# Hybrid layer: gated recurrence, windowed attention, adaptive norms and FFN

A Trainium2 kernel in Tile, and a series of changes to it. Each change is traced through the code, then its result is given.

The kernel computes one layer over 256 rows of width 2048. Weights stream in items of up to 1024 columns: `step` loads items ahead, ScalarE copies each into an F32R part `hi`, VectorE forms the remainder `lo`, and `mm3` accumulates three matmuls per product in PSUM. Between items, Python generators in `posts` and in `Side` objects emit the other work, chosen by a model `clock` and by the slot counters `used` and `room`. `Halves` brings the adaptive-norm weights in through four `araw` slots and some of the 23 `b4` slots; `ada_cols` reduces them into `modc`, from which `modulated` builds `h_hi` and `h_lo`. Tile supplies the semaphores, so an emitted reader waits for the writer emitted before it.

## The inputs

The reference program's inputs, by name, type and shape:

~~~text
x: float32 [1, 256, 2048]
c: float32 [1, 2048]
ada_w: float32 [1, 2048, 12288]
ada_b: float32 [1, 12288]
norm1_g: float32 [1, 2048]
w_in: float32 [1, 2048, 11264]
b_in: float32 [1, 11264]
conv_w: float32 [1, 4, 2048]
conv_b: float32 [1, 2048]
lru_wa: float32 [1, 16, 128, 128]
lru_ba: float32 [1, 2048]
lru_wx: float32 [1, 16, 128, 128]
lru_bx: float32 [1, 2048]
lru_lambda: float32 [1, 2048]
sinks: float32 [1, 16]
w_lru_out: float32 [1, 2048, 2048]
w_attn_out: float32 [1, 2048, 2048]
w_o: float32 [1, 2048, 2048]
norm2_g: float32 [1, 2048]
w_ffn_in: float32 [1, 2048, 11264]
w_ffn_out: float32 [1, 5632, 2048]
final_g: float32 [2048]
~~~

## The kernel

This version passes the check below.

~~~python
import math
from contextlib import ExitStack
import concourse.bass as bass
import concourse.tile as tile
from concourse import mybir
from concourse.masks import make_identity
from concourse._compat import with_exitstack
F32 = mybir.dt.float32
F32R = mybir.dt.float32r
AF = mybir.ActivationFunctionType
ALU = mybir.AluOpType
AX = mybir.AxisListType
PSUM = bass.MemoryType.PSUM
P = 128
D = 2048
S = 256
NK = D // P
HID = 5632
NH = HID // P
EPS = 1e-6
NEG = -1.0e30
QK = 128 ** -0.5
CH = 1024
V_C, V_N1, V_N2 = 0, 16, 32
V_BIN = 48
V_CW = V_BIN + 88
V_CB = V_CW + 64
V_BA, V_BX, V_LAM = V_CB + 16, V_CB + 32, V_CB + 48
V_ADA = V_CB + 64
V_SINK = V_ADA + 96
NV = V_SINK + 16
SL_U, SL_LG, SL_Q, SL_K, SL_V, SL_GL, SL_GA = 0, 4, 8, 12, 13, 14, 18
ADA_T = (0, 1, 2, 3, 4)
PIECES = ((0, 3), (3, 7), (7, 11), (11, 16))
AHEAD, N_HI, N_LO, N_ADA, N_B4 = 6, 4, 3, 4, 23
AHEAD_T = 4.0
SLACK, LATE, T_START = 2.5, 1.5, (32.0, 38.0)
N_SPARE, N_WARM, N_FIRST = 3, 6, 12
N_K = 1
T_PE, T_DVE, T_ACT, T_DMA = 2.62 / 1024, 1.13 / 1024, 0.95 / 1024, 1.46 / 1024
@with_exitstack
def hybrid_layer(
    ctx: ExitStack, tc, vecs, x_t, c_row, ada_k, ada_t, ada_g, w_in, bv_row, lru_w, w_lru, w_att, w_o,
    w_f1, w_f2a, w_f2b, w_f2c, fg_row, out,
):
    nc = tc.nc
    ctx.enter_context(tc.manual_schedule())
    const = ctx.enter_context(tc.tile_pool(name="const", bufs=1))
    wp = ctx.enter_context(tc.tile_pool(name="wp", bufs=1))
    hp = ctx.enter_context(tc.tile_pool(name="hp", bufs=2))
    bp = ctx.enter_context(tc.tile_pool(name="bp", bufs=N_B4))
    ap_ = ctx.enter_context(tc.tile_pool(name="ap", bufs=1))
    sp = ctx.enter_context(tc.tile_pool(name="sp", bufs=2))
    ps_w = ctx.enter_context(tc.tile_pool(name="ps_w", bufs=4, space=PSUM))
    ps_m = ctx.enter_context(tc.tile_pool(name="ps_m", bufs=4, space=PSUM))
    dp = ctx.enter_context(tc.tile_pool(name="dp", bufs=1, space=bass.MemoryType.DRAM))
    used = {"b4": 0, "m": 0}
    room = {"b4": N_B4 - 1, "m": 4}
    def free(b4=0, m=0):
        used["b4"] -= b4
        used["m"] -= m
    def b4(name, dt=F32, shape=(4, S)):
        used["b4"] += 1
        return bp.tile([P, *shape], dt, tag="b4", name=name)
    def wtile(name):
        return ps_w.tile([P, 2, S], F32, tag="w", name=name)
    def mtile(name):
        used["m"] += 1
        return ps_m.tile([P, 512], F32, tag="m", name=name)
    def f32(ap):
        return ap.bitcast(F32)
    def rows(t):
        return slice(t * P, (t + 1) * P)
    c_ = [b4(f"c{i}", F32, (CH,)) for i in range(2)]
    for i in range(2):
        nc.sync.dma_start(c_[i][0:1, :], c_row[:, i * CH:(i + 1) * CH])
    vec = const.tile([P, NV], F32, name="vec")
    nc.sync.dma_start(vec, vecs)
    def load_x(name):
        ts = []
        for q in range(4):
            t = b4(f"{name}{q}")
            nc.sync.dma_start(t, x_t[:, 4 * q:4 * q + 4, :])
            ts.append(t)
        return ts
    xT = load_x("xT")
    ones = const.tile([P, P], F32, name="ones")
    nc.vector.memset(ones, 1.0)
    def warm(n):
        ps = mtile("warm")
        for _ in range(n):
            nc.tensor.matmul(ps[:, 0:P], lhsT=ones, rhs=ones, start=True, stop=True)
        free(m=1)
    warm(N_WARM)
    cact = const.tile([P, NK], F32, name="cact")
    nc.scalar.activation(cact, vec[:, V_C:V_C + NK], AF.Silu)
    crow = ap_.tile([P, D], F32, tag="pal", name="crow")
    sqx = []
    def square(q):
        sqx.append(b4(f"sqx{q}"))
        nc.scalar.activation(sqx[q], xT[q], AF.Square)
        if q > 0:
            nc.vector.tensor_tensor(sqx[0], sqx[0], sqx[q], op=ALU.add)
    for i in range(4):
        ps = mtile(f"c_ps{i}")
        nc.tensor.matmul(
            ps, lhsT=ones[0:1, :], rhs=c_[i // 2][0:1, (i % 2) * 512:(i % 2 + 1) * 512], start=True, stop=True
        )
        nc.scalar.activation(crow[:, i * 512:(i + 1) * 512], ps, AF.Silu)
        for q in ((0, 1), (2,), (3,), ())[i]:
            square(q)
    for n in (2, 1):
        nc.vector.tensor_tensor(sqx[0][:, 0:n, :], sqx[0][:, 0:n, :], sqx[0][:, n:2 * n, :], op=ALU.add)
    free(b4=2, m=4)
    ident = const.tile([P, P], F32, name="ident")
    make_identity(nc, ident)
    mask = const.tile([P, 256], F32, name="mask")
    nc.vector.memset(mask, 0.0)
    nc.gpsimd.affine_select(
        out=mask[:, 0:P], in_=mask[:, 0:P], compare_op=ALU.is_gt, fill=NEG, base=0,
        pattern=[[1, P]], channel_multiplier=-1,
    )
    nc.gpsimd.affine_select(
        out=mask[:, P:256], in_=mask[:, P:256], compare_op=ALU.is_ge, fill=NEG, base=0,
        pattern=[[-1, P]], channel_multiplier=1,
    )
    eps_t = const.tile([P, 1], F32, name="eps_t")
    nc.vector.memset(eps_t, EPS)
    clock = {"pe": 0.0, "dve": 0.0, "act": 0.0, "dma": 0.0}
    def charge(dve=0.0, act=0.0):
        clock["dve"] = max(clock["dve"], clock["pe"]) + dve
        clock["act"] = max(clock["act"], clock["pe"]) + act
    def load_time(cols):
        clock["dma"] = max(clock["dma"], clock["pe"]) + cols * T_DMA
        return clock["dma"] + 2
    posts = []
    streams = []
    sides = []
    def run_posts():
        for g in list(posts):
            try:
                charge(*next(g))
            except StopIteration:
                posts.remove(g)
    class Side:
        def __init__(self, gen, most=1):
            self.gen, self.most = gen, most
            self.cost = next(gen)
        def fits(self):
            c = self.cost
            return all(n == 0 or used[k] + n <= room[k] for k, n in zip(("b4", "m"), c[2:4])) and (len(c) < 5 or c[4]())
        def advance(self, force=False):
            if self.cost is None or not (force or self.fits()):
                return False
            charge(*self.cost[:2])
            self.cost = next(self.gen, None)
            return True
        def finish_to(self, there):
            while not there():
                assert self.advance(True)
        def finish(self, meanwhile):
            while self.cost is not None:
                if not self.advance():
                    clock["pe"] += 1
                    meanwhile()
    def run_sides(end):
        for s in sides:
            for _ in range(s.most):
                if s.cost is None:
                    break
                if max(clock["dve"], clock["pe"]) + s.cost[0] > end + SLACK:
                    if s.fits():
                        return
                    break
                if max(clock["act"], clock["pe"]) + s.cost[1] > end + SLACK or not s.advance():
                    break
    items = []
    live = {}
    at = {"load": 0, "hi": 0, "lo": 0}
    def do_load(i):
        src, cols = items[i][0], items[i][1]
        raw = wp.tile([P, CH], F32, tag="raw", name=f"raw{i}", bufs=AHEAD - 1)
        nc.sync.dma_start(raw[:, :cols], src)
        live[i] = [raw, None, None, load_time(cols)]
    def do_hi(i):
        cols, keep = items[i][1], items[i][4]
        if keep:
            hi = b4(f"hi{i}", F32R, (CH,))
        else:
            hi = wp.tile([P, CH], F32R, tag="hi", name=f"hi{i}", bufs=N_HI)
        nc.scalar.copy(hi[:, :cols], live[i][0][:, :cols])
        clock["act"] = max(clock["act"], live[i][3])
        charge(0, cols * T_ACT)
        live[i][1], live[i][3] = hi, clock["act"]
    def do_lo(i):
        cols, keep = items[i][1], items[i][4]
        if keep:
            lo = b4(f"lo{i}", F32R, (CH,))
        else:
            lo = wp.tile([P, CH], F32R, tag="lo", name=f"lo{i}", bufs=N_LO)
        raw, hi = live[i][0], live[i][1]
        nc.vector.tensor_tensor(lo[:, :cols], raw[:, :cols], f32(hi[:, :cols]), op=ALU.subtract)
        clock["dve"] = max(clock["dve"], live[i][3])
        charge(cols * T_DVE, 0)
        live[i][2], live[i][3] = lo, clock["dve"]
        live[i][0] = None
    def upto(what, fn, n):
        while at[what] < min(n, len(items)):
            fn(at[what])
            at[what] += 1
    def step(i):
        _, cols, mm, post, _, weight = items[i]
        run_posts()
        upto("load", do_load, i + AHEAD)
        upto("hi", do_hi, i + N_HI)
        upto("lo", do_lo, i + N_LO)
        for h in streams:
            h.fetch()
        _, hi, lo, t = live.pop(i)
        clock["pe"] = max(clock["pe"], t)
        end = clock["pe"] + cols * T_PE * weight
        mm(hi, lo)
        run_sides(end)
        clock["pe"] = end
        if post is not None:
            posts.append(post())
    def mm3(ps, l, r, start, stop):
        (lh, ll), (rh, rl) = l, r
        nc.tensor.matmul(ps, lhsT=lh, rhs=rh, start=start, stop=False, skip_group_check=True)
        nc.tensor.matmul(ps, lhsT=lh, rhs=rl, start=False, stop=False, skip_group_check=True)
        nc.tensor.matmul(ps, lhsT=ll, rhs=rh, start=False, stop=stop, skip_group_check=True)
    def add_slab(slab, name, act, k0, k1, post, in_rows=False, before=None):
        banks = []
        def products(a, b):
            def go(hi, lo):
                if a == k0:
                    if before is not None:
                        before()
                    banks.extend(wtile(f"{name}_{k0}_{i}") for i in range(2))
                for kt in range(a, b):
                    first, last = kt == k0, kt == k1 - 1
                    ah, al = act(kt)
                    c0 = (kt - a) * 512
                    if in_rows:
                        w = (hi[:, c0:c0 + 512], lo[:, c0:c0 + 512])
                        for t in range(2):
                            mm3(
                                banks[t].rearrange("p j n -> p (j n)"), (ah[:, rows(t)], al[:, rows(t)]), w, first, last
                            )
                    else:
                        for f in range(4):
                            cs = slice(c0 + f * P, c0 + (f + 1) * P)
                            mm3(
                                banks[f // 2][:, f % 2, :], (hi[:, cs], lo[:, cs]), (ah, al), first and f % 2 == 0, last
                            )
            return go
        for a in range(k0, k1, 2):
            b = min(a + 2, k1)
            items.append((
                slab[:, a * 512:b * 512], (b - a) * 512, products(a, b), (lambda: post(banks)) if b == k1 else None,
                False, 1,
            ))
    modc = const.tile([P, 6, NK], F32, name="modc")
    class Halves:
        def __init__(self, srcs):
            self.srcs, self.got, self.n, self.own = srcs, [], 0, 0
            self.spare, self.limit, self.ahead = lambda: False, len(srcs), AHEAD_T
        def fetch(self):
            while self.n < min(len(self.srcs), self.limit) and clock["dma"] < clock["pe"] + self.ahead:
                if self.own < N_ADA:
                    t = wp.tile([P, CH], F32, tag="araw", name=f"aw{self.n}", bufs=N_ADA)
                    self.own += 1
                    kind = "own"
                elif self.spare():
                    t = b4(f"aw{self.n}", F32, (CH,))
                    kind = "b4"
                else:
                    return
                nc.sync.dma_start(t, self.srcs[self.n])
                self.n += 1
                self.got.append((t, kind, load_time(CH)))
        def here(self):
            return bool(self.got) and self.got[0][2] < clock["pe"] + LATE
        def take(self):
            t, kind, _ = self.got.pop(0)
            if kind == "own":
                self.own -= 1
            else:
                free(b4=1)
            return t
    cols_done = set()
    def ada_cols(todo, halves):
        yield 0, 0
        for m, kt in todo:
            v = V_ADA + m * NK + kt
            start, dst = vec[:, v:v + 1], modc[:, m, kt:kt + 1]
            for j in range(2):
                if not halves.got:
                    halves.fetch()
                yield CH * T_DVE + 0.1, 0, 0, 0, halves.here
                r = halves.take()
                nc.vector.tensor_tensor_reduce(
                    out=r, in0=r, in1=crow[:, j * CH:(j + 1) * CH], op0=ALU.mult, op1=ALU.add, scale=1.0,
                    scalar=start, accum_out=dst,
                )
                start = dst
                halves.fetch()
            if m in (1, 4):
                g = (V_N1 if m == 1 else V_N2) + kt
                nc.vector.scalar_tensor_tensor(dst, dst, 1.0, vec[:, g:g + 1], op0=ALU.add, op1=ALU.mult)
            cols_done.add((m, kt))
    h_hi = hp.tile([P, NK, S], F32R, tag="h", name="h_hi")
    h_lo = hp.tile([P, NK, S], F32R, tag="h", name="h_lo")
    def hact(kt):
        while kt not in h_done:
            if not hmod.advance() and not ada.advance():
                clock["pe"] += 1
                halves.fetch()
        return h_hi[:, kt, :], h_lo[:, kt, :]
    normed = set()
    h_done = set()
    def x_norm(q):
        nc.vector.tensor_tensor(xT[q], xT[q], rx.unsqueeze(1).broadcast_to([P, 4, S]), op=ALU.mult)
        normed.add(q)
    def modulated():
        for kt in range(NK):
            q = kt // 4
            if q not in normed:
                yield 1.13, 0
                x_norm(q)
            yield 0, 0.9, 0, 0, lambda: {(0, kt), (1, kt)} <= cols_done
            tj = sp.tile([P, S], F32, tag="t2", name=f"hx{kt}")
            nc.scalar.activation(
                tj, xT[q][:, kt % 4, :], AF.Identity, bias=modc[:, 0, kt:kt + 1], scale=modc[:, 1, kt:kt + 1],
            )
            nc.scalar.copy(h_hi[:, kt, :], tj)
            yield 0.33, 0
            nc.vector.tensor_tensor(h_lo[:, kt, :], tj, f32(h_hi[:, kt, :]), op=ALU.subtract)
            h_done.add(kt)
        free(b4=4)
    START = [s + g for g in range(4) for s in (SL_U, SL_LG)] + [SL_K, SL_V] + list(range(SL_Q, SL_Q + 4))
    ready = set()
    acc = {}
    def start_post(i, s):
        def post(banks):
            if i == 0:
                acc[s] = b4(f"acc{s}")
            a = acc[s]
            if i > 0:
                for b in range(2):
                    a2 = a[:, 2 * b:2 * b + 2, :]
                    nc.vector.tensor_tensor(a2, banks[b], a2, op=ALU.add)
                yield 1.2, 0
            elif s == SL_V:
                for b in range(2):
                    nc.vector.tensor_tensor(
                        a[:, 2 * b:2 * b + 2, :], banks[b], bvb[0].rearrange("p (j n) -> p j n", n=S), op=ALU.add
                    )
                yield 1.2, 0
            else:
                for f in range(4):
                    v = V_BIN + 4 * s + f
                    nc.scalar.activation(a[:, f, :], banks[f // 2][:, f % 2, :], AF.Identity, bias=vec[:, v:v + 1])
                yield 0, 1.6
            if i == 0 and s == SL_V:
                free(b4=1)
            if i == len(PIECES) - 1:
                ready.add(s)
        return post
    def piece_ready(i):
        k0, k1 = PIECES[i]
        def before():
            if i == len(PIECES) - 1:
                sides[:0] = mix
                halves.spare = lambda: False
        return before
    bvb = []
    def load_bias():
        bvb.append(b4("bvb", F32, (512,)))
        nc.sync.dma_start(bvb[0], bv_row.partition_broadcast(P))
    for i, (k0, k1) in enumerate(PIECES):
        for s in START:
            add_slab(
                w_in[s], f"wi{s}", hact, k0, k1, start_post(i, s), s == SL_V,
                piece_ready(i) if s == START[0] else load_bias if (i, s) == (0, SL_K) else None,
            )
    items[1], items[2] = items[2], items[1]
    bcs = {}
    def ada_rows():
        got = Halves([ada_g[kt, :, j * CH:(j + 1) * CH] for kt in range(NK) for j in range(2)])
        yield 0, 0
        streams.append(got)
        got.fetch()
        pa = ap_.tile([P, D], F32, tag="pal", name="pa")
        for kt in range(NK):
            for j in range(2):
                yield CH * T_DVE, 0, 0, 0, got.here
                raw, p = got.take(), pa[:, j * CH:(j + 1) * CH]
                if kt == 0:
                    nc.vector.tensor_scalar(p, raw, cact[:, 0:1], None, op0=ALU.mult)
                else:
                    nc.vector.scalar_tensor_tensor(p, raw, cact[:, kt:kt + 1], p, op0=ALU.mult, op1=ALU.add)
                got.fetch()
        for c in range(4):
            yield 0.6, 0
            b = V_ADA + 5 * NK + 4 * c
            dg = sp.tile([P, 4, P], F32, tag="t2", name=f"dg{c}")
            nc.vector.tensor_tensor(
                dg, ident.unsqueeze(1).broadcast_to([P, 4, P]), vec[:, b:b + 4].unsqueeze(2).broadcast_to([P, 4, P]),
                op=ALU.mult,
            )
            yield 0, 0, 0, 1
            pb = mtile(f"pb{c}")
            cs = slice(c * 512, (c + 1) * 512)
            nc.tensor.matmul(pb, lhsT=ones, rhs=pa[:, cs], start=True, stop=False)
            nc.tensor.matmul(pb, lhsT=ones, rhs=dg.rearrange("p j n -> p (j n)"), start=False, stop=True)
            yield 0, 0.55
            nc.scalar.copy(pa[:, cs], pb)
            free(m=1)
        bcs[5] = pa
    nsp = const.tile([P, NK], F32, name="nsp")
    psp = const.tile([P, NK], F32, name="psp")
    def decay(_):
        lam = vec[:, V_LAM:V_LAM + NK]
        e_ = sp.tile([P, NK], F32, tag="sm", name="e_")
        z_ = sp.tile([P, NK], F32, tag="sm2", name="z_")
        w_ = sp.tile([P, NK], F32, tag="sm3", name="w_")
        yield 0.2, 0
        nc.vector.tensor_scalar(e_, lam, -1.0, None, op0=ALU.mult)
        nc.vector.tensor_tensor(z_, e_, lam, op=ALU.max)
        yield 0, 1.5
        nc.scalar.activation(z_, z_, AF.Exp, scale=-1.0)
        yield 1, 0
        nc.vector.tensor_scalar(w_, z_, 2.0, None, op0=ALU.add)
        nc.vector.reciprocal(w_, w_)
        nc.vector.tensor_tensor(z_, z_, w_, op=ALU.mult)
        nc.vector.tensor_tensor(w_, z_, z_, op=ALU.mult)
        nc.vector.memset(nsp, 1.0 / 19.0)
        for n in (17, 15, 13, 11, 9, 7, 5, 3, 1):
            if n in (15, 9, 3):
                yield 1, 0
            nc.vector.tensor_tensor(nsp, nsp, w_, op=ALU.mult)
            nc.vector.tensor_scalar(nsp, nsp, 1.0 / n, None, op0=ALU.add)
        yield 1, 0
        nc.vector.tensor_tensor(nsp, nsp, z_, op=ALU.mult)
        nc.vector.tensor_scalar(e_, e_, 0.0, None, op0=ALU.max)
        nc.vector.scalar_tensor_tensor(psp, nsp, 2.0, e_, op0=ALU.mult, op1=ALU.add)
        nc.vector.tensor_scalar(nsp, psp, -8.0, None, op0=ALU.mult)
        nc.vector.tensor_scalar(psp, psp, 8.0, None, op0=ALU.mult)
        ready.add("decay")
    y_hi, y_lo = {}, {}
    def lru(g):
        yield 0, 0, 4, 0, lambda: {SL_U + g, SL_LG + g, "decay"} <= ready
        u, gate = acc[SL_U + g], acc[SL_LG + g]
        lw = b4(f"lw{g}", F32, (2, 4, P))
        uc, r, ig = b4(f"uc{g}"), b4(f"r{g}"), b4(f"ig{g}")
        nc.sync.dma_start(lw, lru_w[g])
        for j in range(4):
            if j % 2 == 0:
                yield 2.4, 0
            h = 4 * g + j
            cw = lambda k: vec[:, V_CW + 16 * k + h:V_CW + 16 * k + h + 1]
            nc.vector.tensor_scalar(
                uc[:, j, :], u[:, j, :], cw(3), vec[:, V_CB + h:V_CB + h + 1], op0=ALU.mult, op1=ALU.add
            )
            for k in range(3):
                d = 3 - k
                nc.vector.scalar_tensor_tensor(
                    uc[:, j, d:], u[:, j, :S - d], cw(k), uc[:, j, d:], op0=ALU.mult, op1=ALU.add
                )
        waiting = []
        def sigmoids():
            for ps, dst, i, vb in waiting:
                for j in range(2):
                    h = 4 * g + 2 * i + j
                    nc.scalar.activation(dst[:, 2 * i + j, :], ps[:, j, :], AF.Sigmoid, bias=vec[:, vb + h:vb + h + 1])
            waiting.clear()
            free(m=2)
        for i in range(2):
            yield 0, 1.4 * i, 0, 2 * (1 - i)
            if i == 1:
                sigmoids()
            for w, dst, vb in ((0, r, V_BA), (1, ig, V_BX)):
                ps = mtile(f"lr{g}{w}{i}").rearrange("p (j n) -> p j n", n=S)
                for j in range(2):
                    nc.tensor.matmul(
                        ps[:, j, :], lhsT=lw[:, w, 2 * i + j, :], rhs=uc[:, 2 * i + j, :],
                        start=j == 0, stop=True, skip_group_check=True,
                    )
                waiting.append((ps, dst, i, vb))
        free(b4=1)
        yield 0, 1.4
        sigmoids()
        a, b2 = b4(f"a{g}"), u
        yield 1.13, 2.8
        nc.vector.tensor_tensor(ig, ig, uc, op=ALU.mult)
        for j in range(4):
            h = 4 * g + j
            if j == 2:
                yield 0, 2.5
            nc.scalar.activation(a[:, j, :], r[:, j, :], AF.Exp, scale=nsp[:, h:h + 1])
            nc.scalar.activation(r[:, j, :], r[:, j, :], AF.Tanh, scale=psp[:, h:h + 1])
        nc.scalar.activation(b2, a, AF.Square)
        yield 1.13, 0
        nc.vector.scalar_tensor_tensor(b2, b2, 1.0, r, op0=ALU.add, op1=ALU.mult)
        yield 0, 2.3
        nc.scalar.activation(b2, b2, AF.Sqrt)
        yield 1.13, 2.3
        nc.vector.tensor_tensor(ig, ig, b2, op=ALU.mult)
        nc.scalar.activation(gate, gate, AF.Gelu_apprx_tanh)
        yield 2.5, 0
        for j in range(4):
            nc.vector.tensor_tensor_scan(uc[:, j, :], a[:, j, :], ig[:, j, :], 0.0, op0=ALU.mult, op1=ALU.add)
        nc.vector.tensor_tensor(uc, uc, gate, op=ALU.mult)
        free(b4=5)
        yield 0, 1
        yh, yl = b4(f"yh{g}", F32R), b4(f"yl{g}", F32R)
        nc.scalar.copy(yh, uc)
        yield 1.13, 0
        nc.vector.tensor_tensor(yl, uc, f32(yh), op=ALU.subtract)
        free(b4=1)
        y_hi[g], y_lo[g] = yh, yl
    at_hi, at_lo = {}, {}
    def attention(g):
        yield 0, 0, 3, 0, lambda: len(y_hi) == 4
        qT, kT = acc[SL_Q + g], acc[SL_K]
        vt = acc[SL_V].rearrange("p (t a) n -> p t (a n)", t=2)
        oh, ol = b4(f"oh{g}", F32R), b4(f"ol{g}", F32R)
        sink = vec[:, V_SINK + 4 * g:V_SINK + 4 * g + 4]
        for blk in range(2):
            nkeys = P * (blk + 1)
            per = 512 // nkeys
            mk = mask[:, 256 - nkeys:]
            yield 0, 0, 0, blk + 1
            pss = []
            for i in range(4 // per):
                ps = mtile(f"s{g}{blk}{i}").rearrange("p (j n) -> p j n", n=nkeys)
                for j in range(per):
                    nc.tensor.matmul(
                        ps[:, j, :], lhsT=qT[:, i * per + j, blk * P:(blk + 1) * P], rhs=kT[:, g, :nkeys],
                        start=j == 0, stop=True, skip_group_check=True,
                    )
                pss.append(ps)
            yield 0.6 * (blk + 1), 0
            if blk == 1:
                used["b4"] -= 1
            sc = b4(f"sc{g}{blk}", F32, (4, nkeys))
            free(m=blk + 1)
            for i, ps in enumerate(pss):
                nc.vector.scalar_tensor_tensor(
                    sc[:, i * per:(i + 1) * per, :], ps, QK, mk.unsqueeze(1).broadcast_to([P, per, nkeys]),
                    op0=ALU.mult, op1=ALU.add,
                )
            mx = sp.tile([P, 4], F32, tag="mx", name=f"mx{g}{blk}")
            nm = sp.tile([P, 4], F32, tag="nm", name=f"nm{g}{blk}")
            den = sp.tile([P, 4], F32, tag="den", name=f"den{g}{blk}")
            es = sp.tile([P, 4], F32, tag="es", name=f"es{g}{blk}")
            yield 0.6 * (blk + 1) + 0.3, 0
            nc.vector.tensor_reduce(mx, sc, axis=AX.X, op=ALU.max)
            nc.vector.tensor_tensor(mx, mx, sink, op=ALU.max)
            nc.vector.tensor_scalar(nm, mx, -1.0, None, op0=ALU.mult)
            nc.vector.tensor_tensor(es, sink, mx, op=ALU.subtract)
            yield 0, 2.0 + 0.5 * blk
            nc.scalar.activation(es, es, AF.Exp)
            for j in range(4):
                nc.scalar.activation(sc[:, j, :], sc[:, j, :], AF.Exp, bias=nm[:, j:j + 1], accum_out=den[:, j:j + 1])
            yield 0.8 + 0.3 * blk, 0
            nc.vector.tensor_tensor(den, den, es, op=ALU.add)
            nc.vector.reciprocal(den, den)
            for j in range(4):
                nc.vector.tensor_scalar(sc[:, j, :], sc[:, j, :], den[:, j:j + 1], None, op0=ALU.mult)
            yield 0, 0, 0, blk + 1
            pts, pTs = [], []
            for kb in range(blk + 1):
                pt = mtile(f"pt{g}{blk}{kb}")
                for j in range(4):
                    nc.tensor.transpose(pt[:, j * P:(j + 1) * P], sc[:, j, kb * P:(kb + 1) * P], ident)
                pts.append(pt)
            yield 0, 0.55 * (blk + 1)
            for kb in range(blk + 1):
                pT = sp.tile([P, 512], F32, tag="t2", name=f"pT{g}{blk}{kb}")
                nc.scalar.copy(pT, pts[kb])
                pTs.append(pT)
            free(m=blk + 1)
            yield 0, 0, 0, 1
            po = mtile(f"o{g}{blk}")
            for kb in range(blk + 1):
                nc.tensor.matmul(po, lhsT=vt[:, kb, g * P:(g + 1) * P], rhs=pTs[kb], start=kb == 0, stop=kb == blk)
            pov = po.rearrange("p (j n) -> p j n", n=P)
            dst = slice(blk * P, (blk + 1) * P)
            yield 0, 0.55
            nc.scalar.copy(oh[:, :, dst], pov)
            yield 0.6, 0
            nc.vector.tensor_tensor(ol[:, :, dst], pov, f32(oh[:, :, dst]), op=ALU.subtract)
            free(m=1)
        free(b4=2)
        at_hi[g], at_lo[g] = oh, ol
    def mixers(todo):
        for f, g in todo:
            yield from f(g)
    gl, ga, m_hi, m_lo = {}, {}, {}, {}
    def gate_post(s, i, to):
        def post(banks):
            dst = b4(f"gate{s}")
            for f in range(4):
                b = V_BIN + 4 * s + f
                nc.scalar.activation(dst[:, f, :], banks[f // 2][:, f % 2, :], AF.Sigmoid, bias=vec[:, b:b + 1])
            to[i] = dst
            yield 0, 1.8
        return post
    def lru_post(s):
        def post(banks):
            if s == 3:
                free(b4=8)
            for i in range(2):
                a2 = gl[s][:, 2 * i:2 * i + 2, :]
                nc.vector.tensor_tensor(a2, banks[i], a2, op=ALU.mult)
            yield 1.2, 0
        return post
    def att_post(s):
        def post(banks):
            for i in range(2):
                a2 = ga[s][:, 2 * i:2 * i + 2, :]
                nc.vector.tensor_tensor(a2, banks[i], a2, op=ALU.mult)
            yield 1.2, 0
            nc.vector.tensor_tensor(ga[s], ga[s], gl[s], op=ALU.add)
            yield 1.13, 0
            mh = b4(f"mh{s}", F32R)
            nc.scalar.copy(mh, ga[s])
            yield 0, 0.95
            ml = b4(f"ml{s}", F32R)
            nc.vector.tensor_tensor(ml, ga[s], f32(mh), op=ALU.subtract)
            m_hi[s], m_lo[s] = mh, ml
            free(b4=2)
            yield 1.13, 0
        return post
    def force(g):
        return any([m.advance() for m in mix])
    def of(his, los, until=None):
        def act(kt):
            g = kt // 4
            while until is not None and g not in los:
                assert until(g), (used, [x.cost for x in mix])
            while until is None and g not in los:
                run_posts()
            return his[kt // 4][:, kt % 4, :], los[kt // 4][:, kt % 4, :]
        return act
    for i in range(4):
        add_slab(w_in[SL_GL + i], f"wgl{i}", hact, 0, NK, gate_post(SL_GL + i, i, gl))
    yact = of(y_hi, y_lo, lambda g: force(g))
    aact = of(at_hi, at_lo, lambda g: force(g))
    for s in range(4):
        add_slab(w_lru[s], f"wl{s}", yact, 0, NK, lru_post(s))
    for i in range(4):
        add_slab(w_in[SL_GA + i], f"wga{i}", hact, 0, NK, gate_post(SL_GA + i, i, ga))
    for s in range(4):
        add_slab(w_att[s], f"wa{s}", aact, 0, NK, att_post(s))
    x1d = dp.tile([S, D], F32, name="x1d")
    x1T, second = [], {}
    def o_post(s):
        def post(banks):
            if s == 0:
                x1T.extend(load_x("x1T"))
                second["fs"] = b4("fs2")
            if s == 3:
                second["banks"] = banks
                return
            yield 0, 0
            for f in range(4):
                xf = x1T[s][:, f, :]
                nc.vector.scalar_tensor_tensor(
                    xf, banks[f // 2][:, f % 2, :], modc[:, 2, 4 * s + f:4 * s + f + 1], xf,
                    op0=ALU.mult, op1=ALU.add,
                )
            yield 1.3, 0
            sq = b4(f"sq{s}")
            nc.scalar.activation(sq, x1T[s], AF.Square)
            yield 0, 0.95
            nc.vector.tensor_reduce(second["fs"][:, s, :], sq.rearrange("p k s -> p s k"), axis=AX.X, op=ALU.add)
            yield 1.14, 0
        return post
    mact = of(m_hi, m_lo)
    def x_first():
        ada.finish(halves.fetch)
    for s in range(4):
        add_slab(w_o[s], f"wo{s}", mact, 0, NK, o_post(s), before=x_first if s == 3 else None)
    def rows_of(s, t):
        pt = mtile(f"ptx{s}{t}")
        for j in range(4):
            nc.tensor.transpose(pt[:, j * P:(j + 1) * P], x1T[s][:, j, rows(t)], ident)
        return pt
    def rows_out(s, t, pt):
        xr = b4(f"xr{s}{t}", F32, (512,))
        nc.scalar.copy(xr, pt)
        nc.sync.dma_start(x1d[rows(t), s * 512:(s + 1) * 512], xr)
        free(b4=1, m=1)
    h2 = {}
    def second_norm():
        sides[:] = [ada_ffn]
        run_posts()
        while posts:
            run_posts()
        banks, fs = second["banks"], second["fs"]
        hh = h2["hi"] = hp.tile([P, NK, S], F32R, tag="h", name="h2_hi")
        hl = h2["lo"] = hp.tile([P, NK, S], F32R, tag="h", name="h2_lo")
        ps = mtile("r2_ps")[:, 0:S]
        for s in range(3):
            nc.tensor.matmul(ps, lhsT=ones, rhs=fs[:, s, :], start=s == 0, stop=False, skip_group_check=True)
        pts = [rows_of(0, 0), rows_of(0, 1)]
        sq = b4("sq3")
        for f in range(4):
            xf = x1T[3][:, f, :]
            nc.vector.scalar_tensor_tensor(
                xf, banks[f // 2][:, f % 2, :], modc[:, 2, 12 + f:13 + f], xf, op0=ALU.mult, op1=ALU.add
            )
            nc.scalar.activation(sq[:, f, :], xf, AF.Square)
        for f in range(4):
            nc.tensor.matmul(ps, lhsT=ones, rhs=sq[:, f, :], start=False, stop=f == 3, skip_group_check=True)
        r2 = b4("r2")[:, 0, :]
        nc.scalar.activation(r2, ps, AF.Sqrt, bias=eps_t, scale=1.0 / D)
        nc.vector.reciprocal(r2, r2)
        free(m=1)
        for t in range(2):
            rows_out(0, t, pts[t])
        for t in range(2):
            rows_out(1, t, rows_of(1, t))
        def scaled(p):
            for kt in (2 * p, 2 * p + 1):
                xk = x1T[kt // 4][:, kt % 4, :]
                nc.vector.scalar_tensor_tensor(xk, xk, modc[:, 4, kt:kt + 1], r2, op0=ALU.mult, op1=ALU.mult)
        def high(p):
            for kt in (2 * p, 2 * p + 1):
                nc.scalar.activation(
                    hh[:, kt, :], x1T[kt // 4][:, kt % 4, :], AF.Identity, bias=modc[:, 3, kt:kt + 1]
                )
        def low(p):
            for kt in (2 * p, 2 * p + 1):
                nc.vector.scalar_tensor_tensor(
                    hl[:, kt, :], x1T[kt // 4][:, kt % 4, :], modc[:, 3, kt:kt + 1], f32(hh[:, kt, :]),
                    op0=ALU.add, op1=ALU.subtract,
                )
        def rest():
            pts = []
            for p in range(NK // 2):
                if p < 4:
                    rows_out(2 + p // 2, p % 2, rows_of(2 + p // 2, p % 2))
                for stage, ahead in ((low, 1), (scaled, 3), (high, 2)):
                    if p + ahead < NK // 2:
                        stage(p + ahead)
                yield 1.33, 1.4
        scaled(0)
        high(0)
        low(0)
        scaled(1)
        high(1)
        scaled(2)
        charge(3.5, 1.6)
        posts.append(rest())
    h2act = lambda kt: (h2["hi"][:, kt, :], h2["lo"][:, kt, :])
    f_hi, f_lo, silu = {}, {}, {}
    def gate_f_post(s):
        def post(banks):
            sg = silu[s] = b4(f"sg{s}")
            for i in range(2):
                nc.scalar.activation(sg[:, 2 * i:2 * i + 2, :], banks[i], AF.Silu)
            yield 0, 1.1
        return post
    def up_f_post(s):
        def post(banks):
            sg = silu.pop(s)
            for i in range(2):
                a2 = sg[:, 2 * i:2 * i + 2, :]
                nc.vector.tensor_tensor(a2, banks[i], a2, op=ALU.mult)
            yield 1.2, 0
            fh = b4(f"fh{s}", F32R)
            nc.scalar.copy(fh, sg)
            yield 0, 0.95
            fl = b4(f"fl{s}", F32R)
            nc.vector.tensor_tensor(fl, sg, f32(fh), op=ALU.subtract)
            f_hi[s], f_lo[s] = fh, fl
            yield 1.13, 0
        return post
    for s in range(11):
        add_slab(w_f1[s], f"fg{s}", h2act, 0, NK, gate_f_post(s), before=second_norm if s == 0 else None)
        add_slab(w_f1[11 + s], f"fu{s}", h2act, 0, NK, up_f_post(s))
    fact = of(f_hi, f_lo)
    fin = {}
    def last_first():
        ada_ffn.finish(streams[-1].fetch)
        x2 = fin["x2"] = hp.tile([P, 2, D], F32, tag="h", name="x2")
        fin["fg"] = hp.tile([P, D], F32, tag="h", name="fgb")
        fin["ss"] = const.tile([P, 2, 4], F32, name="ss3")
        for n in range(3):
            for t in range(2):
                pool, tag = ((ps_w, "w"), (ps_m, "m"))[n // 2]
                fin[t, n] = pool.tile([P, 512], F32, tag=tag, name=f"pf{t}{n}")
    def fetch_last():
        yield 0, 0
        nc.sync.dma_start(fin["fg"], fg_row.partition_broadcast(P))
        for t in range(2):
            yield 0, 0
            nc.sync.dma_start(fin["x2"][:, t, :], x1d[rows(t), :])
    def out_products(jobs, t2=(0, 1), hold=None, after=None):
        def go(hi, lo):
            if hold is not None:
                hold.extend((hi, lo, j) for j in jobs)
            if jobs[0][0] == 0 and jobs[0][1] == 0:
                last_first()
                sides.append(Side(fetch_last()))
            for t in t2:
                for kt in sorted({j[0] for j in jobs}):
                    ah, al = fact(kt)
                    mine = [j for j in jobs if j[0] == kt]
                    for k, (l, w) in enumerate(((ah, hi), (ah, lo), (al, hi))):
                        for _, n, c0 in mine:
                            if (t, n) not in fin:
                                fin[t, n] = mtile(f"pl{t}")
                            nc.tensor.matmul(
                                fin[t, n], lhsT=l[:, rows(t)], rhs=w[:, c0:c0 + 512],
                                start=kt == 0 and k == 0, stop=kt == NH - 1 and k == 2,
                            )
            if after is not None:
                after()
        return go
    def residual(t, n):
        x2, ds_ = fin["x2"][:, t, n * 512:(n + 1) * 512], slice(n * 512, (n + 1) * 512)
        y = sp.tile([P, 512], F32, tag="t2", name=f"y{t}{n}")
        nc.vector.tensor_tensor(y, fin[t, n], bcs[5][:, ds_], op=ALU.mult)
        nc.vector.tensor_tensor(x2, y, x2, op=ALU.add)
        yield
        nc.scalar.activation(y, x2, AF.Square, accum_out=fin["ss"][:, t, n:n + 1])
    def first_blocks():
        for n in range(3):
            for t in range(2):
                g = residual(t, n)
                next(g)
                yield 1.2, 0
                next(g, None)
                yield 0, 0.7
        for t in range(2):
            x2 = fin["x2"][:, t, :3 * 512]
            nc.vector.tensor_tensor(x2, x2, fin["fg"][:, :3 * 512], op=ALU.mult)
            yield 1.7, 0
    for kt in range(0, NH, 2):
        for i in range(2):
            items.append((w_f2a[kt + i], CH, out_products([(kt + i, 0, 0), (kt + i, 1, 512)]), None, False, 1))
        items.append((
            w_f2b[kt // 2], CH, out_products([(kt, 2, 0), (kt + 1, 2, 512)]),
            first_blocks if kt == NH - 2 else None, False, 1,
        ))
    N_HOLD = 4
    held = []
    def finish(t):
        for _ in residual(t, 3):
            pass
        st = sp.tile([P, 1], F32, tag="st", name=f"st3{t}")
        nc.vector.tensor_reduce(st, fin["ss"][:, t, :], axis=AX.X, op=ALU.add)
        r = sp.tile([P, 1], F32, tag="r3", name=f"r3{t}")
        nc.scalar.activation(r, st, AF.Sqrt, bias=eps_t, scale=1.0 / D)
        nc.vector.reciprocal(r, r)
        x2, fg, o = fin["x2"][:, t, :], fin["fg"], out[rows(t), :]
        nc.scalar.activation(x2[:, :1024], x2[:, :1024], AF.Copy, scale=r)
        nc.sync.dma_start(o[:, :1024], x2[:, :1024])
        nc.vector.scalar_tensor_tensor(x2[:, 1536:], x2[:, 1536:], r, fg[:, 1536:], op0=ALU.mult, op1=ALU.mult)
        nc.vector.tensor_scalar(x2[:, 1024:1536], x2[:, 1024:1536], r, None, op0=ALU.mult)
        nc.sync.dma_start(o[:, 1024:], x2[:, 1024:])
    def last_rows():
        for hi, lo, j in held:
            out_products([j], (1,))(hi, lo)
    for kt in range(0, NH, 2):
        late = kt >= NH - 2 * N_HOLD
        items.append((
            w_f2c[kt // 2], CH,
            out_products(
                [(kt, 3, 0), (kt + 1, 3, 512)], (0,) if late else (0, 1), held if late else None,
                last_rows if kt == NH - 2 else None,
            ),
            None, late, 0.5 if late else 1,
        ))
    todo = iter([(decay, 0)] + [(f, g) for f in (lru, attention) for g in range(4)])
    mix = [Side(mixers(todo)) for _ in range(2)]
    ada_ffn = Side(ada_rows())
    cols = [(m, kt) for kt in range(NK) for m in (1, 0) if m == 0 or kt >= N_K] + [(m, kt) for m in (2, 4, 3) for kt in range(NK)]
    halves = Halves([
        ada_t[ADA_T.index(m), kt, :, j * CH:(j + 1) * CH] for m, kt in cols for j in range(2)
    ])
    ada = Side(ada_cols(cols, halves), 3)
    hmod = Side(modulated(), 2)
    sides.extend((hmod, ada))
    first = []
    for kt in range(N_K):
        parts = []
        for j in range(2):
            r = b4(f"ak{kt}{j}", F32, (CH,))
            nc.sync.dma_start(r, ada_k[kt, :, j * CH:(j + 1) * CH])
            parts.append(r)
        first.append(parts)
    for n, w in ((2, 1), (6, 2), (10, AHEAD - 1)):
        halves.spare = lambda: halves.n < n
        halves.fetch()
        upto("load", do_load, w)
    rx_ps = mtile("rx_ps")[:, 0:S]
    nc.tensor.matmul(rx_ps, lhsT=ones, rhs=sqx[0][:, 0, :], start=True, stop=True)
    rx = const.tile([P, S], F32, name="rx")
    nc.scalar.activation(rx, rx_ps, AF.Sqrt, bias=eps_t, scale=1.0 / D)
    free(b4=4, m=1)
    scales = []
    for kt, halves_k in enumerate(first):
        ps = mtile(f"sc{kt}")
        for k in range(NK):
            h, c0 = halves_k[k // 8], (k % 8) * P
            nc.tensor.matmul(
                ps[:, 0:1], lhsT=h[:, c0:c0 + P], rhs=cact[:, k:k + 1], start=k == 0, stop=k == NK - 1
            )
        scales.append(ps)
    def scale_col(kt):
        v = V_ADA + NK + kt
        dst = modc[:, 1, kt:kt + 1]
        nc.vector.tensor_tensor(dst, scales[kt][:, 0:1], vec[:, v:v + 1], op=ALU.add)
        nc.vector.scalar_tensor_tensor(dst, dst, 1.0, vec[:, V_N1 + kt:V_N1 + kt + 1], op0=ALU.add, op1=ALU.mult)
        cols_done.add((1, kt))
        free(b4=2, m=1)
    halves.spare = lambda: len(halves.got) - halves.own < N_SPARE
    halves.limit, halves.ahead = N_FIRST, 1e9
    def until(cols):
        while not cols <= cols_done:
            ada.advance(True)
    ada.advance(True)
    until({(0, 0)})
    nc.vector.reciprocal(rx, rx)
    hmod.advance()
    scale_col(0)
    hmod.advance(True)
    upto("hi", do_hi, 1)
    ada.advance(True)
    hmod.advance(True)
    upto("lo", do_lo, 1)
    until({(1, 1), (0, 1)})
    hmod.advance(True)
    upto("hi", do_hi, 2)
    ada.advance(True)
    hmod.advance(True)
    upto("lo", do_lo, 2)
    until({(1, 2), (0, 2)})
    hmod.advance(True)
    upto("hi", do_hi, 4)
    hmod.advance(True)
    upto("lo", do_lo, 4)
    halves.limit, halves.ahead = len(halves.srcs), AHEAD_T
    streams.append(halves)
    clock.update(pe=T_START[0], dve=T_START[1], act=T_START[1])
    for i in range(len(items)):
        step(i)
    finish(0)
    finish(1)
def _layout(i):
    import numpy as np
    f = lambda n: np.asarray(i[n])
    col = lambda v: v.reshape(-1, P).T
    def slabs(w):
        n = w.shape[1] // 512
        return w.reshape(NK, P, n, 512).transpose(2, 1, 0, 3).reshape(n, P, NK * 512)
    def pairs(w):
        return w.reshape(NH // 2, 2, P, 512).transpose(0, 2, 1, 3).reshape(NH // 2, P, CH)
    ada_w, ada_b = f("ada_w")[0], f("ada_b")[0]
    vecs = np.concatenate(
        [col(f("c")[0]), col(f("norm1_g")[0]), col(f("norm2_g")[0]), col(f("b_in")[0])]
        + [col(f("conv_w")[0, k]) for k in range(4)]
        + [col(f("conv_b")[0]), col(f("lru_ba")[0]), col(f("lru_bx")[0]), col(f("lru_lambda")[0]), col(ada_b)]
        + [np.broadcast_to(f("sinks")[0], (P, 16))],
        axis=1,
    )
    a_t = np.stack([ada_w[:, m * D:(m + 1) * D].T.reshape(NK, P, D) for m in ADA_T])
    lru = np.stack([f("lru_wa")[0], f("lru_wx")[0]]).reshape(2, 4, 4, P, P).transpose(1, 3, 0, 2, 4)
    w2 = f("w_ffn_out")[0]
    a_k = ada_w[:, D:D + N_K * P].reshape(NK, P, N_K, P).transpose(2, 1, 0, 3).reshape(N_K, P, D)
    made = {
        "vecs": vecs, "x_t": f("x")[0].T.reshape(NK, P, S).transpose(1, 0, 2), "c_row": f("c"), "ada_k": a_k,
        "ada_t": a_t, "ada_g": ada_w[:, 5 * D:].reshape(NK, P, D),
        "w_in": slabs(f("w_in")[0]), "bv_row": f("b_in")[0, 6656:7168], "lru_w": lru,
        "w_lru": slabs(f("w_lru_out")[0]), "w_att": slabs(f("w_attn_out")[0]), "w_o": slabs(f("w_o")[0]),
        "w_f1": slabs(f("w_ffn_in")[0]), "w_f2a": w2[:, :CH].reshape(NH, P, CH),
        "w_f2b": pairs(w2[:, CH:CH + 512]), "w_f2c": pairs(w2[:, CH + 512:]),
        "fg_row": f("final_g"),
    }
    return {k: np.ascontiguousarray(v) for k, v in made.items()}
def kernel(**inputs):
    import concourse.bacc as _bacc
    from concourse.bass_utils import run_bass_kernel_spmd as _run
    nc = _bacc.Bacc("TRN2", target_bir_lowering=False, num_devices=1)
    arrays, args = {}, []
    for name, a in _layout(inputs).items():
        arrays[f"in_{name}_dram"] = a
        args.append(
            nc.dram_tensor(f"in_{name}_dram", a.shape, mybir.dt.from_np(a.dtype), kind="ExternalInput").ap()
        )
    args.append(nc.dram_tensor("out_dram", (S, D), F32, kind="ExternalOutput").ap())
    with tile.TileContext(nc) as tc:
        hybrid_layer(tc, *args)
    r = _run(nc, [arrays], core_ids=[0])
    return r.results[0]["out_dram"].reshape(1, S, D)
~~~

## The check

Each version is built for the chip and then run in the instruction-level simulator with its race detector on. The run must end, and the outputs must be finite and agree with the reference within bounds. A version can fail by a data race (a PSUM bank conflict among them), a semaphore race, a deadlock, NaN or inf, wrong values, a read of memory that it has not written, or a refusal by the build. The simulator fills memory that was never written with NaN and refuses most reads of bytes that still belong to an earlier tile. Tile gives a tile its slot at its first write; tiles of one tag take their slots in the order in which the code first writes them, while other ready work may be reordered; a deadlock over slots is found when the kernel is built.

## Change 1, to the kernel above

~~~diff
--- before.py
+++ after.py
@@ -134,7 +134,6 @@
         clock["dma"] = max(clock["dma"], clock["pe"]) + cols * T_DMA
         return clock["dma"] + 2
     posts = []
-    streams = []
     sides = []
     def run_posts():
         for g in list(posts):
@@ -158,11 +157,10 @@
         def finish_to(self, there):
             while not there():
                 assert self.advance(True)
-        def finish(self, meanwhile):
+        def finish(self):
             while self.cost is not None:
                 if not self.advance():
                     clock["pe"] += 1
-                    meanwhile()
     def run_sides(end):
         for s in sides:
             for _ in range(s.most):
@@ -214,8 +212,6 @@
         upto("load", do_load, i + AHEAD)
         upto("hi", do_hi, i + N_HI)
         upto("lo", do_lo, i + N_LO)
-        for h in streams:
-            h.fetch()
         _, hi, lo, t = live.pop(i)
         clock["pe"] = max(clock["pe"], t)
         end = clock["pe"] + cols * T_PE * weight
@@ -264,9 +260,9 @@
     class Halves:
         def __init__(self, srcs):
             self.srcs, self.got, self.n, self.own = srcs, [], 0, 0
-            self.spare, self.limit, self.ahead = lambda: False, len(srcs), AHEAD_T
+            self.spare = lambda: False
         def fetch(self):
-            while self.n < min(len(self.srcs), self.limit) and clock["dma"] < clock["pe"] + self.ahead:
+            while self.n < len(self.srcs):
                 if self.own < N_ADA:
                     t = wp.tile([P, CH], F32, tag="araw", name=f"aw{self.n}", bufs=N_ADA)
                     self.own += 1
@@ -315,7 +311,6 @@
         while kt not in h_done:
             if not hmod.advance() and not ada.advance():
                 clock["pe"] += 1
-                halves.fetch()
         return h_hi[:, kt, :], h_lo[:, kt, :]
     normed = set()
     h_done = set()
@@ -354,7 +349,7 @@
             elif s == SL_V:
                 for b in range(2):
                     nc.vector.tensor_tensor(
-                        a[:, 2 * b:2 * b + 2, :], banks[b], bvb[0].rearrange("p (j n) -> p j n", n=S), op=ALU.add
+                        a[:, 2 * b:2 * b + 2, :], banks[b], bvb.rearrange("p (j n) -> p j n", n=S), op=ALU.add
                     )
                 yield 1.2, 0
             else:
@@ -374,22 +369,17 @@
                 sides[:0] = mix
                 halves.spare = lambda: False
         return before
-    bvb = []
-    def load_bias():
-        bvb.append(b4("bvb", F32, (512,)))
-        nc.sync.dma_start(bvb[0], bv_row.partition_broadcast(P))
     for i, (k0, k1) in enumerate(PIECES):
         for s in START:
             add_slab(
                 w_in[s], f"wi{s}", hact, k0, k1, start_post(i, s), s == SL_V,
-                piece_ready(i) if s == START[0] else load_bias if (i, s) == (0, SL_K) else None,
+                piece_ready(i) if s == START[0] else None,
             )
     items[1], items[2] = items[2], items[1]
     bcs = {}
     def ada_rows():
         got = Halves([ada_g[kt, :, j * CH:(j + 1) * CH] for kt in range(NK) for j in range(2)])
         yield 0, 0
-        streams.append(got)
         got.fetch()
         pa = ap_.tile([P, D], F32, tag="pal", name="pa")
         for kt in range(NK):
@@ -681,7 +671,7 @@
         return post
     mact = of(m_hi, m_lo)
     def x_first():
-        ada.finish(halves.fetch)
+        ada.finish()
     for s in range(4):
         add_slab(w_o[s], f"wo{s}", mact, 0, NK, o_post(s), before=x_first if s == 3 else None)
     def rows_of(s, t):
@@ -786,7 +776,7 @@
     fact = of(f_hi, f_lo)
     fin = {}
     def last_first():
-        ada_ffn.finish(streams[-1].fetch)
+        ada_ffn.finish()
         x2 = fin["x2"] = hp.tile([P, 2, D], F32, tag="h", name="x2")
         fin["fg"] = hp.tile([P, D], F32, tag="h", name="fgb")
         fin["ss"] = const.tile([P, 2, 4], F32, name="ss3")
@@ -921,7 +911,6 @@
         cols_done.add((1, kt))
         free(b4=2, m=1)
     halves.spare = lambda: len(halves.got) - halves.own < N_SPARE
-    halves.limit, halves.ahead = N_FIRST, 1e9
     def until(cols):
         while not cols <= cols_done:
             ada.advance(True)
@@ -946,8 +935,8 @@
     upto("hi", do_hi, 4)
     hmod.advance(True)
     upto("lo", do_lo, 4)
-    halves.limit, halves.ahead = len(halves.srcs), AHEAD_T
-    streams.append(halves)
+    bvb = b4("bvb", F32, (512,))
+    nc.sync.dma_start(bvb, bv_row.partition_broadcast(P))
     clock.update(pe=T_START[0], dve=T_START[1], act=T_START[1])
     for i in range(len(items)):
         step(i)
~~~

The change drops the clock and limit pacing of `Halves.fetch` and the `streams` refills, makes `Side.finish` take no callback, and loads `bvb` once before the step loop. Two things are to be checked: whether the `b4` and `araw` tiles written by unpaced fetches, with `bvb` held beside them, always get slots, and whether every wait of `ada` and `ada_ffn` on `here` can end.

In the loop over `(n, w)`, `fetch` writes four `araw` tiles, then six `b4` tiles under `halves.n < n` with n at 6 and 10. With four `xT`, four `sqx` and two `ak` tiles that is 16 of 23 `b4` slots. Afterwards `len(halves.got) - halves.own < N_SPARE` lets a `b4` half be written only while fewer than three are held; the opening sequence takes ten halves, which brings the six down to three. In the step loop, while it stands, only `xT`, the 14 `acc` tiles and `bvb` take `b4` slots besides: at most 4 + 3 + 14 = 21, or 18 with `bvb`, whose reader runs when `acc` holds ten. `piece_ready` then makes `spare` False. An `araw` tile is written only after the read of the one four before it, because each `fetch` follows the reading instruction. All of them get slots.

Every `take()` is followed by a `fetch` that stops only at full slots or at the end of `srcs`, so `got` is never empty while a half is due. `got[0][2]` is a fixed number, and `hact` and `Side.finish` add 1 to `clock["pe"]` whenever nothing advances, so `here` turns true. `x_first` drains `ada` before `ada_ffn` fetches, which leaves it all four `araw` slots.

Verdict: it passes the check.

Result: the version passed the check.

## Change 2, on top of change 1

~~~diff
--- before.py
+++ after.py
@@ -33,10 +33,9 @@
 ADA_T = (0, 1, 2, 3, 4)
 PIECES = ((0, 3), (3, 7), (7, 11), (11, 16))
 AHEAD, N_HI, N_LO, N_ADA, N_B4 = 6, 4, 3, 4, 23
-AHEAD_T = 4.0
-SLACK, LATE, T_START = 2.5, 1.5, (32.0, 38.0)
-N_SPARE, N_WARM, N_FIRST = 3, 6, 12
-N_K = 1
+SLACK, LATE = 2.0, 1.5
+N_SPARE = 3
+N_K = 2
 T_PE, T_DVE, T_ACT, T_DMA = 2.62 / 1024, 1.13 / 1024, 0.95 / 1024, 1.46 / 1024
 @with_exitstack
 def hybrid_layer(
@@ -86,31 +85,15 @@
     xT = load_x("xT")
     ones = const.tile([P, P], F32, name="ones")
     nc.vector.memset(ones, 1.0)
-    def warm(n):
-        ps = mtile("warm")
-        for _ in range(n):
-            nc.tensor.matmul(ps[:, 0:P], lhsT=ones, rhs=ones, start=True, stop=True)
-        free(m=1)
-    warm(N_WARM)
     cact = const.tile([P, NK], F32, name="cact")
     nc.scalar.activation(cact, vec[:, V_C:V_C + NK], AF.Silu)
     crow = ap_.tile([P, D], F32, tag="pal", name="crow")
-    sqx = []
-    def square(q):
-        sqx.append(b4(f"sqx{q}"))
-        nc.scalar.activation(sqx[q], xT[q], AF.Square)
-        if q > 0:
-            nc.vector.tensor_tensor(sqx[0], sqx[0], sqx[q], op=ALU.add)
     for i in range(4):
         ps = mtile(f"c_ps{i}")
         nc.tensor.matmul(
             ps, lhsT=ones[0:1, :], rhs=c_[i // 2][0:1, (i % 2) * 512:(i % 2 + 1) * 512], start=True, stop=True
         )
         nc.scalar.activation(crow[:, i * 512:(i + 1) * 512], ps, AF.Silu)
-        for q in ((0, 1), (2,), (3,), ())[i]:
-            square(q)
-    for n in (2, 1):
-        nc.vector.tensor_tensor(sqx[0][:, 0:n, :], sqx[0][:, 0:n, :], sqx[0][:, n:2 * n, :], op=ALU.add)
     free(b4=2, m=4)
     ident = const.tile([P, P], F32, name="ident")
     make_identity(nc, ident)
@@ -885,12 +868,23 @@
             nc.sync.dma_start(r, ada_k[kt, :, j * CH:(j + 1) * CH])
             parts.append(r)
         first.append(parts)
-    for n, w in ((2, 1), (6, 2), (10, AHEAD - 1)):
-        halves.spare = lambda: halves.n < n
+        halves.spare = lambda: halves.n < 2 * kt + 2
         halves.fetch()
-        upto("load", do_load, w)
+        upto("load", do_load, kt + 1)
+    halves.spare = lambda: halves.n < 2 * N_K + 4
+    halves.fetch()
+    upto("load", do_load, AHEAD - 1)
+    sqx = []
+    for q in range(4):
+        sq = b4(f"sqx{q}")
+        nc.scalar.activation(sq, xT[q], AF.Square)
+        sqx.append(sq)
+        if q in (1, 2):
+            nc.vector.tensor_tensor(sqx[0], sqx[0], sq, op=ALU.add)
     rx_ps = mtile("rx_ps")[:, 0:S]
-    nc.tensor.matmul(rx_ps, lhsT=ones, rhs=sqx[0][:, 0, :], start=True, stop=True)
+    for q in (0, 3):
+        for k in range(4):
+            nc.tensor.matmul(rx_ps, lhsT=ones, rhs=sqx[q][:, k, :], start=q + k == 0, stop=q + k == 6)
     rx = const.tile([P, S], F32, name="rx")
     nc.scalar.activation(rx, rx_ps, AF.Sqrt, bias=eps_t, scale=1.0 / D)
     free(b4=4, m=1)
@@ -911,33 +905,27 @@
         cols_done.add((1, kt))
         free(b4=2, m=1)
     halves.spare = lambda: len(halves.got) - halves.own < N_SPARE
-    def until(cols):
-        while not cols <= cols_done:
-            ada.advance(True)
     ada.advance(True)
-    until({(0, 0)})
+    ada.advance(True)
     nc.vector.reciprocal(rx, rx)
-    hmod.advance()
+    x_norm(0)
+    ada.advance(True)
     scale_col(0)
-    hmod.advance(True)
+    hmod.finish_to(lambda: 0 in h_done)
     upto("hi", do_hi, 1)
-    ada.advance(True)
-    hmod.advance(True)
     upto("lo", do_lo, 1)
-    until({(1, 1), (0, 1)})
-    hmod.advance(True)
+    while (0, 1) not in cols_done:
+        ada.advance(True)
+    scale_col(1)
+    hmod.finish_to(lambda: 1 in h_done)
     upto("hi", do_hi, 2)
-    ada.advance(True)
-    hmod.advance(True)
     upto("lo", do_lo, 2)
-    until({(1, 2), (0, 2)})
-    hmod.advance(True)
-    upto("hi", do_hi, 4)
-    hmod.advance(True)
-    upto("lo", do_lo, 4)
+    while (0, 2) not in cols_done:
+        ada.advance(True)
+    hmod.finish_to(lambda: 2 in h_done)
     bvb = b4("bvb", F32, (512,))
     nc.sync.dma_start(bvb, bv_row.partition_broadcast(P))
-    clock.update(pe=T_START[0], dve=T_START[1], act=T_START[1])
+    clock.update(pe=0.0, dve=0.0, act=0.0, dma=0.0)
     for i in range(len(items)):
         step(i)
     finish(0)
~~~

The change removes the warm-up matmuls, moves the squares behind the first loads, sets `N_K` to 2, and rewrites the opening sequence with a direct `x_norm(0)` and `hmod.finish_to`. Two things are to be checked: whether the matmuls into `rx_ps` sum all sixteen squared chunks, and whether `xT[0]` is multiplied by `rx` exactly once, counting `modulated` as well.

VectorE adds `sqx[1]` and `sqx[2]` into `sqx[0]`, whose four slices then cover twelve chunks; `sqx[3]` covers the other four. Eight matmuls against `ones` read four slices of each, with `start` only at `q + k == 0` and `stop` only at 6. They form one accumulation group, so `rx_ps` sums all sixteen chunks, and `rx` is right after the reciprocal.

`hmod = Side(modulated(), 2)` is built earlier, and `Side.__init__` runs `self.cost = next(gen)`. `normed` is empty then, so for `kt` 0 the generator passes `if q not in normed:` and stops at `yield 1.13, 0`, with `x_norm(q)` as its next line. The direct `x_norm(0)` multiplies `xT[0]` and fills `normed`, but the suspended generator is already past the test.

`hmod.finish_to(lambda: 0 in h_done)` resumes it, and its first forced advance calls `x_norm(0)` again. `xT[0]` now holds x times `rx` squared before `hx0` is computed. In chunks 0 to 3 of `h_hi` and `h_lo` the scaled term carries an extra factor `rx` into every `w_in` product, and the finite outputs are wrong.

Verdict: it gives wrong values.

Result: the version gave wrong values.

~~~text
output 0 (1, 256, 2048): relative error 3.007e-02 (under 2e-2 is asked for); farthest at (0, 78, 254): -7.770914077758789 for -4.036756992340088
~~~

## Change 3, to the kernel above

~~~diff
--- before.py
+++ after.py
@@ -99,7 +99,7 @@
     def square(q):
         sqx.append(b4(f"sqx{q}"))
         nc.scalar.activation(sqx[q], xT[q], AF.Square)
-        if q > 0:
+        if q in (1, 2):
             nc.vector.tensor_tensor(sqx[0], sqx[0], sqx[q], op=ALU.add)
     for i in range(4):
         ps = mtile(f"c_ps{i}")
@@ -109,8 +109,6 @@
         nc.scalar.activation(crow[:, i * 512:(i + 1) * 512], ps, AF.Silu)
         for q in ((0, 1), (2,), (3,), ())[i]:
             square(q)
-    for n in (2, 1):
-        nc.vector.tensor_tensor(sqx[0][:, 0:n, :], sqx[0][:, 0:n, :], sqx[0][:, n:2 * n, :], op=ALU.add)
     free(b4=2, m=4)
     ident = const.tile([P, P], F32, name="ident")
     make_identity(nc, ident)
~~~

The change adds only `sqx[1]` and `sqx[2]` into `sqx[0]` and deletes the two additions that fold the four chunks of `sqx[0]` into one. Two things are to be checked: whether the `sqx` tiles keep valid `b4` slots until their last reader, and whether what the matmul into `rx_ps` reads holds the squares of all sixteen chunks of `xT`.

Each `square(q)` writes one `b4` tile. With two `c_` tiles, four `xT`, four `sqx` and two `ak` tiles, twelve of the 23 slots are touched before `rx_ps`. The opening `fetch` calls stay within three `araw` tiles there. `free(b4=4, m=1)`, which only lowers the slot counters, stands after the matmul into `rx_ps`, the last reader of `sqx[0]`; Tile itself keeps every `sqx` tile's slot as long as it is needed.

That matmul has `rhs=sqx[0][:, 0, :]` with `start=True, stop=True`: one slice of 256 columns, summed over the 128 partitions by `ones`. Under `if q in (1, 2):`, slice 0 of `sqx[0]` holds the squares of chunks 0, 4 and 8. Slices 1 to 3 are no longer folded into slice 0, and nothing reads `sqx[3]`. So `rx_ps` sums 3 chunks of 16.

The Sqrt still scales by `1.0 / D` with D = 2048, so the mean square comes out near 3/16 of its value, and after the reciprocal `rx` is about 2.3 times too large. `x_norm` multiplies all of `xT` by it; the outputs stay finite and are wrong.

Verdict: it gives wrong values.

Result: the version gave wrong values.

~~~text
output 0 (1, 256, 2048): relative error 8.283e-01 (under 2e-2 is asked for); farthest at (0, 22, 755): -7.254868507385254 for -62.7533073425293
~~~
